# A change to a kernel

A Trainium2 kernel in raw Bass. Each change is traced through the code before it is run; then its result is given, and at the end why.

## The inputs

From the reference program:

~~~python
D_MODEL = 1024
BATCH = 1
SEQ = 1024
DEPTH = 2
N_META = 16
BLOCK = 128
WINDOW = 128
A_HEADS = 8
A_KV_HEADS = 2
A_HEAD_DIM = 64
A_WIDTH = A_HEADS * A_HEAD_DIM
B_HEADS = 8
B_NOPE_DIM = 64
B_ROPE_DIM = 32
B_V_DIM = 64
B_WIDTH = B_HEADS * B_V_DIM
Q_LORA_RANK = 256
KV_LORA_RANK = 128
MIX_WIDTH = A_WIDTH + B_WIDTH
IN_SIZES = (A_WIDTH, A_KV_HEADS * A_HEAD_DIM, A_KV_HEADS * A_HEAD_DIM, A_WIDTH,
            Q_LORA_RANK, KV_LORA_RANK, B_ROPE_DIM, B_WIDTH)
IN_WIDTH = 2 * A_WIDTH + 2 * A_KV_HEADS * A_HEAD_DIM + Q_LORA_RANK + KV_LORA_RANK + B_ROPE_DIM + B_WIDTH
N_BUCKETS = 32
MAX_DISTANCE = 128
ROPE_THETA = 10000.0
EPS = 1e-6
kernel_name = "hymba_swa_mla_hybrid_encoder"
_drawn_inputs = setup_inputs
def setup_inputs(seed: int = 0) -> dict:
    key = jax.random.key(seed)
    ks = jax.random.split(key, 16)
    f32 = jnp.float32
    nrm = lambda k, s, sc: jax.random.normal(k, s, f32) * sc
    gain = lambda k, s: 1.0 + 0.1 * jax.random.normal(k, s, f32)
    return {
        "x": nrm(ks[0], (BATCH, SEQ, D_MODEL), 1.0),
        "meta_tokens": nrm(ks[1], (N_META, D_MODEL), 1.0),
        "rel_bias_table": nrm(ks[2], (N_BUCKETS, A_HEADS), 0.5),
        "norm_in": gain(ks[3], (DEPTH, D_MODEL)),
        "w_in": nrm(ks[4], (DEPTH, D_MODEL, IN_WIDTH), D_MODEL ** -0.5),
        "sink_a": nrm(ks[5], (DEPTH, A_HEADS), 0.5),
        "norm_q_lat": gain(ks[6], (DEPTH, Q_LORA_RANK)),
        "w_uq": nrm(ks[7], (DEPTH, Q_LORA_RANK, B_HEADS * (B_NOPE_DIM + B_ROPE_DIM)), Q_LORA_RANK ** -0.5),
        "norm_kv_lat": gain(ks[8], (DEPTH, KV_LORA_RANK)),
        "w_ukv": nrm(ks[9], (DEPTH, KV_LORA_RANK, B_HEADS * (B_NOPE_DIM + B_V_DIM)), KV_LORA_RANK ** -0.5),
        "norm_out_a": gain(ks[10], (DEPTH, A_WIDTH)),
        "norm_out_b": gain(ks[11], (DEPTH, B_WIDTH)),
        "w_out": nrm(ks[12], (DEPTH, MIX_WIDTH, D_MODEL), MIX_WIDTH ** -0.5),
        "norm_final": gain(ks[13], (D_MODEL,)),
    }
def setup_inputs(seed=0):
    import zlib
    import numpy as np
    out = dict(_drawn_inputs(seed))
    spreads = {}
    factors = {'sink_a': 8.0}
    for name, (base, spread) in spreads.items():
        noise = np.random.default_rng([zlib.crc32(name.encode()), seed]).standard_normal(out[name].shape)
        drawn = base * np.exp(spread * noise) if base else spread * noise
        out[name] = __import__('jax').numpy.asarray(drawn.astype(out[name].dtype))
    for name, factor in factors.items():
        out[name] = (out[name] * factor).astype(out[name].dtype)
    return out
~~~

## The kernel

This version passes the check below. Parts that the changes do not touch are left out, as marked.

~~~python
import numpy as np
import concourse.bass as bass
from concourse import mybir
F32 = mybir.dt.float32
F32R = mybir.dt.float32r
ALU = mybir.AluOpType
ACT = mybir.ActivationFunctionType
AX = mybir.AxisListType
ds = bass.ds
P = 128
D = 1024
KD = D // P
SEQ = 1024
META = 16
L = META + SEQ
DEPTH = 2
NB = SEQ // P
TILES = NB + 1
CH = 348
NC = 3
LP = NC * CH
HEADS = 8
GROUPS = 2
GH = HEADS // GROUPS
DH = 64
ROPE = 32
NOPE = 64
QD = NOPE + ROPE
# ... lines 29 to 32 left out
START = 6
MASKED = -1e30
WTILES = 34
W_LAT, W_HEAD, W_GATE, W_OUT = 6, 10, 18, 26
WIDE = WTILES - 1 - HEADS
MLA_SCALE = float(QD) ** -0.5
COL_K, COL_V, COL_GA, COL_CQ, COL_KR, COL_GB = 512, 640, 768, 1280, 1664, 1696
STATS = 15
ROOTS = 9
# ... lines 42 to 44 left out
def tok(t):
    return (0, META) if t == 0 else (META + P * (t - 1), P)
def kcol(t):
    return 0 if t == 0 else KPAD + P * (t - 1)
def build(nc, tokens_t, rel_bias_table, sinks, gains_in, gains_latent, gains_out, gain_final, w_narrow, w_wide,
          w_heads, rotary, bucket_onehot, identity, out):
    cursor = [16512]
    def sb(name, shape, dt):
        n = int(np.prod(shape[1:])) * 4
        t = nc.alloc_sbuf_tensor_at(name, shape, dt, offset=cursor[0])
        cursor[0] += (n + 31) // 32 * 32
        assert cursor[0] <= nc.sbuf_usable_end, (name, cursor[0])
        return t
    HY = sb("residual_or_outputs", [P, KD, LP], F32)
    UH = sb("act_hi", [P, KD, LP], F32R)
    UL = sb("act_lo", [P, KD, LP], F32R)
    WR = sb("w_raw_tile", [P, KD, P], F32)
    WH = [sb(f"w_hi_{i}", [P, KD, P], F32R) for i in range(2)]
    WL = [sb(f"w_lo_{i}", [P, KD, P], F32R) for i in range(2)]
    IDR = sb("ident", [P, P], F32R)
    GIN = sb("gain_in", [P, DEPTH, KD], F32)
    GLAT = sb("gain_latents", [P, DEPTH, 3], F32)
    GOUT = sb("gain_out", [P, DEPTH, KD], F32)
    GFIN = sb("gain_final", [P, KD], F32)
    EPSC = sb("eps", [P, 1], F32)
    VA = [sb("v_ones_0", [P, TILES, P], F32)]
    MZ = sb("neg_max_cols", [P, QD + TILES], F32R)
# ... lines 72 to 79 left out
    RST = sb("rstd", [P, CH], F32)
# ... lines 81 to 86 left out
    VTW = PW[0:DH].rearrange("p s n -> p (s n)")
    NUM = sb("win_outputs", [P, 512], F32)
    DEN = sb("win_denominators", [P, 512], F32)
    QDUP = sb("win_q_hi_twice", [P, GH, LP], F32R)
    QLO = sb("win_q_lo_negmax", [DH + 1, GH, LP], F32R)
    KS = sb("win_k_hi_over_lo", [P, KPAD + SEQ], F32R)
# ... lines 93 to 99 left out
    MZW = sb("win_neg_max_cols", [P, GH, DH + 1], F32R)
    MX = sb("win_max", [P, GH], F32)
    MX2 = sb("win_max_meta", [P, GH], F32)
    TTS = sb("win_max_scratch", [P, 2, META + 3 * P], F32)
    cursor[0] = base
    LH = sb("latent_hi", [P, 3, LP], F32R)
    LL = sb("latent_lo", [P, 3, LP], F32R)
# ... lines 107 to 114 stand in the diff
    VT = sb("values_t", [P, LP], F32)
    ROT = sb("rotary_table", [P, LP], F32)
# ... lines 117 to 129 stand in the diff
    out_mem = dict(sq=[sb(f"out_squares_{i}", [P, 4, CH], F32) for i in range(NC)],
                   ss=[sb(f"out_square_sums_{i}", [P, CH], F32) for i in range(NC)])
    ps = nc.alloc_psum_tensor("banks", [P, 8, 512], F32)
    hd = nc.dram_tensor("residual_spill", (P, KD, LP), F32, kind="Internal").ap()
# ... lines 134 to 157 left out
    st_sq, st_ss, st_ms, st_rt, st_rst = (sem(n) for n in ("st_sq", "st_ss", "st_ms", "st_rt", "st_rst"))
    u_norm, u_hi, u_lo_dve, u_lo_pool = (sem(n) for n in ("u_norm", "u_hi", "u_lo_dve", "u_lo_pool"))
    n_sq, n_acc = sem("next_squares"), sem("next_sums")
    w_hi, w_split = sem("w_hi"), sem("w_split")
# ... lines 162 to 165 left out
    we_done, we_max, we_neg, we_row, we_evac = (sem(n) for n in ("we_done", "we_max", "we_neg", "we_row", "we_evac"))
    w_out, w_recip, w_norm = sem("w_out"), sem("w_recip"), sem("w_norm")
    lat_done, lat_used, lat_norm, lat_hi, lat_lo = (sem(n) for n in ("lat_done", "lat_used", "lat_norm", "lat_hi", "lat_lo"))
    mla_init = sem("mla_init")
    kr_rot, kr_add, kr_hi, kr_lo = (sem(n) for n in ("kr_rot", "kr_add", "kr_hi", "kr_lo"))
    q_done, q_used, q_add, q_hi, q_lo = (sem(n) for n in ("q_done", "q_used", "q_add", "q_hi", "q_lo"))
    k_done, k_used, k_hi = sem("k_done"), sem("k_used"), sem("k_hi")
    v_done, v_copied = sem("v_done"), sem("v_copied")
    m_est, m_max, m_row, m_evac = sem("m_est"), sem("m_max"), sem("m_row"), sem("m_evac")
# ... lines 175 to 183 left out
    FIRST_TILE = [sum(len(band(i)) for i in range(b)) for b in range(TILES + 1)]
    WS = FIRST_TILE[TILES]
    def three(pe, out_ap, ah, al, bh, bl, start=True, stop=True):
        pe.matmul(out_ap, ah, bh, start=start, stop=False)
        pe.matmul(out_ap, al, bh, start=False, stop=False)
        return pe.matmul(out_ap, ah, bl, start=False, stop=stop)
    def chunk(c):
        return slice(CH * c, CH * (c + 1))
    def key_pieces(c):
        if c == 0:
# ... lines 194 to 199 stand in the diff
        return ((0, 1), (2, 3), (), ())[i] if len(band(b)) < 4 else ((0, 1), (2,), (3,), ())[i]
    block_ctx = nc.Block()
    block = block_ctx.__enter__()
    @block.sync
    def _(sp):
# ... lines 205 to 211 left out
        for dst, src in ((GIN, gains_in), (GLAT, gains_latent), (GOUT, gains_out), (GFIN, gain_final)):
# ... lines 213 to 215 left out
        sp.nop(nofuse=True)
# ... lines 217 to 219 left out
        def weights(n, dst, src):
            sp.wait_ge(w_split, START + n)
            sp.nop(nofuse=True)
            sp.dma_start(dst, src).then_inc(dma_w, 16)
        def wide(l, idx, i):
            weights(WTILES * l + idx, WR[:], w_wide[ds(WIDE * l + i, 1)].rearrange("a p k n -> p (a k) n"))
# ... lines 226 to 228 left out
        with sp.Fori(0, DEPTH) as l:
            def load_bias(g):
# ... lines 231 to 235 left out
                for dst, start, parts, n in (
# ... lines 237 to 245 left out
                    sp.dma_start(dst, skew(g, start, parts, n)).then_inc(dma_bias, 16)
            sp.wait_ge(const_pool, START + 7)
            sp.nop(nofuse=True)
            for g in range(GROUPS):
                wide(l, 3 * g, g)
                wide(l, 3 * g + 1, 2 + 2 * g)
                if g == 0:
                    sp.wait_ge(u_norm, START + 6 * l + 6)
                    sp.nop(nofuse=True)
# ... lines 255 to 263 stand in the diff
            with sp.Fori(0, HEADS) as h:
                weights(WTILES * l + W_HEAD + h, WR[:, 0:3, :],
                        w_heads[ds(8 * l + h, 1)].rearrange("a p k n -> p (a k) n"))
# ... lines 267 to 291 left out
    def _(pool):
# ... lines 293 to 297 left out
        pool.nop(nofuse=True)
        pool.memset(VA[0][0:KM, 0, 0:DH], 0.0).then_inc(const_pool, 1)
        pool.wait_ge(const_pool, START + 4)
        pool.nop(nofuse=True)
        pool.memset(TBL[32:33, :], 1.0).then_inc(const_pool, 1)
        pool.wait_ge(const_pool, START + 5)
        pool.nop(nofuse=True)
# ... lines 305 to 307 left out
        pool.nop(nofuse=True)
        pool.memset(WR[:, :, DH:P], 0.0).then_inc(const_pool, 1)
        def split(n, slot, nk, done, count, cols=P):
# ... lines 311 to 319 left out
        pool.nop(nofuse=True)
        with pool.Fori(0, DEPTH) as l:
            def wsplit(idx, slot, nk, done, count, cols=P):
                split(WTILES * l + idx, slot, nk, done, count, cols)
# ... lines 324 to 335 left out
            for ap, v in ((BTM[0:KM], MASKED), (BM0[:], MASKED), (MZW[:].bitcast(F32), 0.0),
                          (KS[:, 0:KPAD].bitcast(F32), 0.0), (KH1[:, 0:KPAD].bitcast(F32), 0.0)):
                last = pool.memset(ap, v)
# ... lines 339 to 342 left out
            with pool.Fori(0, GROUPS) as g:
# ... lines 344 to 350 left out
                pool.tensor_copy(BM0[SINK_ROW:SINK_ROW + 1, :, :],
                                 sk.unsqueeze(2).broadcast_to([1, GH, META])).then_inc(win_rows, 1)
# ... lines 353 to 355 left out
                split(WTILES * l + 3 * g + 2, 0, KD, wq_done, q0 + 3)
                split(WTILES * l + 3 * g + 3, 0, KD, wq_done, q0 + 9)
                split(WTILES * l + 3 * g + 4, 1, KD, wq_done, q0 + 6)
# ... lines 359 to 370 stand in the diff
                latent_lo(0, c)
            wsplit(W_HEAD, 0, 3, lat_done, 12 * l + 9)
            for c in range(NC):
                latent_lo(1, c)
            pool.wait_ge(lat_lo, START + 6 * l + 6)
            pool.nop(nofuse=True)
            for i in range(2):
                pool.memset(KAH[i][QD:QD + 1, :].bitcast(F32), 1.0)
                last = pool.memset(QH[i][QD:QD + 1, L:LP].bitcast(F32), 0.0)
            last.then_inc(mla_init, 1)
            pool.wait_ge(mla_init, START + 2 * l + 2)
# ... lines 382 to 387 stand in the diff
            wsplit(W_GATE + 1, 1, KD, k_done, 3 * (8 * l + 8))
            pool.wait_ge(m_norm, START + 24 * l + 24)
            pool.nop(nofuse=True)
            def denominators(j, u, half):
                for c in range(NC):
                    pool.wait_ge(st_rt, START + STATS * l + 9 + 3 * half + c + 1)
# ... lines 394 to 408 left out
            for c in range(NC):
# ... lines 410 to 412 left out
                pool.tensor_tensor(UL[:, k, chunk(c)], HY[:, k, chunk(c)], UH[:, k, chunk(c)].bitcast(F32),
                                   ALU.subtract).then_inc(z_pool, 1)
            next_gate_tile(KD - 1, 1)
            with pool.Fori(0, 3) as jp:
                for u in range(2):
                    split(WTILES * l + W_OUT + 2 + 2 * jp + u, u, KD, o_done, 24 * l + 3 * (2 * jp + u + 1))
# ... lines 419 to 426 stand in the diff
        act.wait_ge(const_pool, START + 1)
        act.wait_ge(ones_set, START + 1)
        for c in range(NC):
# ... lines 430 to 433 left out
        with act.Fori(0, DEPTH) as l:
# ... lines 435 to 445 left out
            with act.Fori(0, GROUPS) as g:
# ... lines 447 to 468 left out
                def row(b):
                    a, nq = tok(b)
# ... lines 471 to 481 left out
                for b in range(TILES):
                    nq = tok(b)[1]
                    tiles = band(b)
                    for i, t in enumerate(tiles):
                        X = 2 * WS * l + WS * g + FIRST_TILE[b] + i
# ... lines 487 to 490 left out
                        act.wait_ge(ws_biased, START + X + 1)
                        act.activation(PW[0:rows, s, 0:GH * nq], PW[0:rows, s, 0:GH * nq], ACT.Exp).then_inc(ws_exp, 1)
                        if b > 0 and i == 1:
                            finish(b - 1)
# ... lines 495 to 525 stand in the diff
                    if main:
                        X = 27 * G + s
                        rows = META if s % 9 == 0 else P
                        i = 27 * par + s
                        act.wait_ge(m_s, START + X + 1)
                        act.wait_ge(m_pv, START + X + 1 - PROB_SLOTS)
                        act.activation(P32[i % PROB_SLOTS][0:rows, :], ps[0:rows, 3 + i % 2, 0:CH], ACT.Exp,
                                       scale=MLA_SCALE).then_inc(m_exp, 1)
                    if main and s == 4:
                        max_row(G, 2, par)
                    if not prep:
# ... lines 537 to 558 stand in the diff
                act_head(8 * l + 2 * p + 2, 0, True, True)
            act_head(8 * l + 7, 1, True, False)
            def gate_exp(jp, u):
# ... lines 562 to 592 left out
            with act.Fori(0, KD // 2) as jp:
                for u in range(2):
                    for c in range(NC):
# ... lines 596 to 599 left out
                        act.activation(SQ[0][:, NC * u + c, :], y, ACT.Square).then_inc(n_sq, 1)
        for c in range(NC):
            act.wait_ge(st_rst, START + ROOTS * DEPTH + c)
            roots(STATS * DEPTH + c, D, RT[:])
    @block.vector
    def _(dve):
# ... lines 606 to 612 stand in the diff
            dve.wait_ge(st_rst, START + mr + 1)
            dve.nop(nofuse=True)
        dve.wait_ge(dma_const, 16 * 5)
        dve.tensor_scalar(NSINK[:], SINKS[:], -1.0, None, ALU.mult).then_inc(const_dve, 1)
# ... lines 617 to 620 left out
        def gain(t, l, k):
            return t[:, ds(l, 1), ds(k, 1)].rearrange("p a k -> p (a k)")
        for c in range(NC):
            sums(c, c, c, norm_mem, KD)
        with dve.Fori(0, DEPTH) as l:
# ... lines 626 to 629 left out
            for c in range(NC):
# ... lines 631 to 637 left out
                for k in range(KD):
                    last = dve.scalar_tensor_tensor(U32[c % 2][:, k, :], HY[:, k, chunk(c)], gain(GIN, l, k), RST[:], ALU.mult, ALU.mult)
# ... lines 640 to 642 left out
            with dve.Fori(0, GROUPS) as g:
# ... lines 644 to 690 left out
                def finish(b):
# ... lines 692 to 697 left out
                    for e in blocks:
                        a, nq = tok(e)
                        r0 = DH * (e % 2)
                        for hh in range(2):
                            def part(t):
                                return t[r0:r0 + DH, 0:w].rearrange("p (i h q) -> p i h q", i=2, h=2)[:, :, hh, :]
                            last = dve.tensor_tensor(HY[DH * hh:DH * hh + DH, ds(2 * g, 2), a:a + nq], part(NUM), part(DEN), ALU.mult)
                        last.then_inc(w_norm, 1)
                for b in range(TILES):
                    w = GH * tok(b)[1]
                    tiles = band(b)
                    for i, t in enumerate(tiles):
                        X = 2 * WS * l + WS * g + FIRST_TILE[b] + i
# ... lines 711 to 721 left out
                        dve.tensor_tensor(PW[0:rows, s % 4, 0:w].rearrange("p (h q) -> p h q", h=GH),
                                          ps[0:rows, 3 + s % 2, 0:w].rearrange("p (h q) -> p h q", h=GH), bias, ALU.add).then_inc(ws_biased, 1)
                        for hh in est_heads(b, i):
                            maximum(b + 1, hh)
                        if est_heads(b, i) and est_heads(b, i)[-1] == GH - 1:
                            negate(b + 1)
                        if i == 2 and b % 2 == 1:
                            if b == 1:
# ... lines 730 to 770 stand in the diff
                dve.wait_ge(m_pv, START + 27 * G + 9 * c + 9)
                dve.wait_ge(m_norm, START + C)
                dve.reciprocal(T2[0:DH, :], ps[DH:P, bank, 0:CH]).then_inc(m_recip, 1)
# ... lines 774 to 777 left out
                dve.tensor_tensor(y, ps[0:DH, bank, 0:CH], T2[0:DH, :], ALU.mult).then_inc(m_norm, 1)
            def dve_head(G, par, main, prep, pair, pair_before):
                n = 1 - par
# ... lines 781 to 815 stand in the diff
                dve_head(8 * l + 2 * p + 2, 0, True, True, 5 + p, 4 + p)
            dve_head(8 * l + 7, 1, True, False, 7, 7)
            normalise(8 * l + 7, 1, 2, 7)
# ... lines 819 to 891 left out
    def _(pe):
        def mean_square(m, slot, mem):
            pe.wait_ge(st_ss, START + m + 1)
            pe.wait_ge(st_rt, START + m)
            pe.matmul(ps[:, 7, 0:CH], ONES[:], mem["ss"][slot][:], start=True, stop=True).then_inc(st_ms, 1)
# ... lines 897 to 903 left out
        def project(slot, c, m_cols, nk=KD, src=(UH, UL), k0=0, w_k0=0, bank0=0, last_k_ready=None):
            o = ps[0:m_cols, bank0 + c, 0:CH]
            for k in range(nk):
                if k == nk - 1 and last_k_ready is not None:
                    pe.wait_ge(z_last, START + last_k_ready)
                mm = three(pe, o, WH[slot][:, w_k0 + k, 0:m_cols], WL[slot][:, w_k0 + k, 0:m_cols],
                           src[0][:, k0 + k, chunk(c)], src[1][:, k0 + k, chunk(c)], start=(k == 0), stop=(k == nk - 1))
            return mm
        with pe.Fori(0, DEPTH) as l:
# ... lines 913 to 916 left out
            with pe.Fori(0, GROUPS) as g:
# ... lines 918 to 975 left out
                for x, (b, i) in enumerate(STEPS):
                    a, nq = tok(b)
# ... lines 978 to 983 left out
                    bank = ps[0:r, 3 + x % 2, 0:w].rearrange("p (h q) -> p h q", h=GH)
# ... lines 985 to 992 left out
                    if len(band(b)) == 2 and i == 1:
                        rows(b + 1)
                values(WS - 2)
# ... lines 996 to 1013 stand in the diff
                    c, t = s // 9, s % 9
                    r = META if t == 0 else P
                    bank = 5 + (3 * par + c) % 2
                    if t == 0:
                        pe.wait_ge(m_norm, START + 3 * G + c - 1)
                    pe.wait_ge(m_exp, START + 27 * G + s + 1)
                    pe.matmul(ps[:, bank, 0:CH], VA[par][0:r, t, :], P32[(27 * par + s) % PROB_SLOTS][0:r, :],
                              start=(t == 0), stop=(t == 8)).then_inc(m_pv, 1)
                return values
            def pe_head(h, par, main, prep, values_before):
                G = 8 * l + h
# ... lines 1025 to 1040 stand in the diff
                        c, t = s // 9, s % 9
                        a, r = tok(t)
                        if s == 0:
                            pe.wait_ge(q_lo, START + 3 * G + 3)
                            pe.wait_ge(k_used, START + 3 * G + 3)
                            pe.wait_ge(v_copied, START + 2 * G + 2)
                        if t == 0:
                            pe.wait_ge(m_evac, START + 3 * G + c + 1)
                        buf = (27 * par + s) % 2
                        pe.wait_ge(m_exp, START + X - 1)
                        o = ps[0:r, 3 + buf, 0:CH]
                        pe.matmul(o, KAH[par][:, a:a + r], QH[par][:, chunk(c)], start=True, stop=False)
# ... lines 1053 to 1108 stand in the diff
                pe_head(2 * p + 2, 0, True, True, values_of)
            last_values = pe_head(7, 1, True, False, values_of_head(6, 0))
            for s in range(27 - LAG, 27):
                last_values(s)
            def gate(jp, u):
                pe.wait_ge(w_split, START + WTILES * l + W_GATE + 2 * jp + u + 1)
# ... lines 1115 to 1159 left out
    wide = [keys_values, w_in[:, :, 0:512], w_in[:, :, COL_CQ:COL_CQ + 384], w_in[:, :, COL_GA:COL_GA + 512],
            w_in[:, :, COL_GB:COL_GB + 512], w_out]
# ... lines 1162 to 1210 left out
~~~

## The check

Each version is built for the chip and then run in the instruction-level simulator with its race detector on. The run must end, and the outputs must be finite and agree with the reference within bounds. A version can fail by a data race, a semaphore race, a deadlock, NaN or inf, wrong values, a read of memory that it has not written, or a refusal by the build. The simulator fills memory that was never written with NaN and refuses most reads of bytes that still belong to an earlier tile.

## Change 1, to the kernel above

~~~diff
--- before.py
+++ after.py
@@ -107,8 +107,10 @@
     KAH = [sb(f"k_hi_{i}", [QD + 1, LP], F32R) for i in range(2)]
     KAL = [sb(f"k_lo_{i}", [QD, LP], F32R) for i in range(2)]
     q_base = cursor[0]
-    QH = [sb(f"q_hi_{i}", [QD + 1, LP], F32R) for i in range(2)]
-    QL = [sb(f"q_lo_{i}", [QD, LP], F32R) for i in range(2)]
+    QH, QL = [], []
+    for i in range(2):
+        QH.append(sb(f"q_hi_{i}", [QD + 1, LP], F32R))
+        QL.append(sb(f"q_lo_{i}", [QD, LP], F32R))
     p_base = cursor[0]
     P32 = [sb(f"probs_{i}", [P, CH], F32) for i in range(PROB_SLOTS)]
     VA.append(sb("v_ones_1", [P, TILES, P], F32))
@@ -117,13 +119,13 @@
     T1 = sb("rotated", [QD, CH], F32)
     T2 = sb("recip_and_rotated", [QD, CH], F32)
     cursor[0] = q_base
+    LSS = [sb(f"lat_square_sums_{i}", [P, CH], F32) for i in range(NC)]
     LAT = sb("latents", [P, 3, LP], F32)
-    LRT = sb("lat_root", [P, CH], F32)
-    LRST = sb("lat_rstd", [P, CH], F32)
     assert cursor[0] <= p_base
     cursor[0] = p_base
-    lat_mem = dict(sq=[sb(f"latent_squares_{i}", [P, 2, CH], F32) for i in range(NC)],
-                   ss=[VT[:, CH * c:CH * (c + 1)] for c in range(NC)], rt=LRT, rst=LRST)
+    LSQ = [sb(f"latent_squares_{i}", [P, 2, CH], F32) for i in range(2)]
+    lat_mem = dict(sq=LSQ, ss=LSS, rt=sb("lat_root", [P, CH], F32), rst=sb("lat_rstd", [P, CH], F32))
+    LRST = lat_mem["rst"]
     cursor[0] = base
     GE = [sb(f"gate_{i}", [P, CH], F32) for i in range(2 * NC)]
     ROOTY = sb("root_outputs", [P, 2, LP], F32)
@@ -194,6 +196,7 @@
             return [(0, META, 0), (META, CH - META, KPAD)]
         n = min(CH, L - CH * c)
         return [(0, n, CH * c - META + KPAD)]
+    LATENT = ((slice(0, 1), slice(2, 3)), (slice(1, 3), slice(0, 2)))
     def est_heads(b, i):
         if b == NB:
             return ()
@@ -255,9 +258,10 @@
                     sp.dma_start(hd[:, :, :], HY[:]).then_inc(dma_spill, 16)
                 wide(l, 3 * g + 2, 3 + 2 * g)
                 load_bias(g)
-            for i in range(3):
-                wide(l, W_LAT + i, 6 + i)
-            weights(WTILES * l + W_LAT + 3, WR[:, :, 0:2 * ROPE], w_narrow[ds(l, 1)].rearrange("a p k n -> p (a k) n"))
+            wide(l, W_LAT, 8)
+            weights(WTILES * l + W_LAT + 1, WR[:, :, 0:2 * ROPE], w_narrow[ds(l, 1)].rearrange("a p k n -> p (a k) n"))
+            wide(l, W_LAT + 2, 6)
+            wide(l, W_LAT + 3, 7)
             sp.wait_ge(w_norm, START + 18 * l + 18)
             sp.nop(nofuse=True)
             sp.dma_start(ROT[:], rotary[:, :]).then_inc(dma_rot, 16)
@@ -359,12 +363,12 @@
             pool.wait_ge(w_norm, START + 18 * l + 18)
             pool.nop(nofuse=True)
             wsplit(W_LAT + 2, 0, KD, lat_done, 12 * l + 3)
-            wsplit(W_LAT + 3, 1, KD, lat_done, 12 * l + 6, 2 * ROPE)
+            wsplit(W_LAT + 3, 1, KD, lat_done, 12 * l + 6)
             def latent_lo(i, c):
-                k = slice(0, 2) if i == 0 else slice(2, 3)
+                src, dst = LATENT[i]
                 pool.wait_ge(lat_hi, START + 6 * l + 3 * i + c + 1)
                 pool.nop(nofuse=True)
-                pool.tensor_tensor(LL[:, k, chunk(c)], LAT[:, k, chunk(c)], LH[:, k, chunk(c)].bitcast(F32),
+                pool.tensor_tensor(LL[:, dst, chunk(c)], LAT[:, src, chunk(c)], LH[:, dst, chunk(c)].bitcast(F32),
                                    ALU.subtract).then_inc(lat_lo, 1)
             pool.memset(VA[1][:, :, DH:P], 1.0).then_inc(mla_init, 1)
             for c in range(NC):
@@ -382,6 +386,8 @@
             pool.nop(nofuse=True)
             wsplit(W_HEAD + 1, 1, 3, lat_done, 12 * l + 12)
             with pool.Fori(0, 3) as p:
+                pool.wait_ge(q_done, START + 3 * (8 * l + 2 * p + 1))
+                pool.nop(nofuse=True)
                 wsplit(W_HEAD + 2 * p + 2, 0, 3, k_done, 3 * (8 * l + 2 * p + 1))
                 wsplit(W_HEAD + 2 * p + 3, 1, 3, k_done, 3 * (8 * l + 2 * p + 2))
             wsplit(W_GATE, 0, KD, k_done, 3 * (8 * l + 7))
@@ -419,8 +425,9 @@
     @block.scalar
     def _(act):
         def squares(m, slot, src, mem, n):
-            act.wait_ge(st_ss, START + m - NC + 1)
-            act.activation(mem["sq"][slot][:, 0:n, :], src, ACT.Square).then_inc(st_sq, 1)
+            slots = len(mem["sq"])
+            act.wait_ge(st_ss, START + m - slots + 1)
+            act.activation(mem["sq"][slot % slots][:, 0:n, :], src, ACT.Square).then_inc(st_sq, 1)
         def roots(m, width, out_ap):
             act.wait_ge(st_ms, START + m + 1)
             act.activation(out_ap, ps[:, 7, 0:CH], ACT.Sqrt, bias=EPSC[:], scale=1.0 / width).then_inc(st_rt, 1)
@@ -495,31 +502,65 @@
                     if len(tiles) == 2:
                         row(b + 1)
                 finish(NB)
-            def latent_hi(i, c):
-                k = slice(0, 2) if i == 0 else slice(2, 3)
-                act.wait_ge(lat_norm, START + 6 * l + 3 * i + c + 1)
-                act.activation(LH[:, k, chunk(c)], LAT[:, k, chunk(c)], ACT.Copy).then_inc(lat_hi, 1)
-            m = STATS * l + 3
-            for c in range(NC):
-                act.wait_ge(lat_used, START + 9 * l + 3 + c + 1)
-                squares(m + c, c, LAT[:, 0:2, chunk(c)], lat_mem, 2)
-            for c in range(NC):
-                act.wait_ge(st_rst, START + ROOTS * l + 3 + c)
-                roots(m + c, 256, LRT[:])
-                act.wait_ge(lat_used, START + 9 * l + 6 + c + 1)
-                squares(m + 3 + c, c, LAT[:, 2:3, chunk(c)], lat_mem, 1)
-                latent_hi(0, c)
-            for c in range(NC):
-                act.wait_ge(st_rst, START + ROOTS * l + 6 + c)
-                roots(m + 3 + c, 128, LRT[:])
-                act.wait_ge(kr_add, START + 3 * l + c + 1)
-                act.activation(KAH[0][NOPE:QD, chunk(c)], T1[NOPE:QD, :], ACT.Copy)
-                act.activation(KAH[1][NOPE:QD, chunk(c)], T1[NOPE:QD, :], ACT.Copy).then_inc(kr_hi, 1)
-                latent_hi(1, c)
             def max_row(G, r, slot):
                 a, n = ((0, 400), (400, 384), (784, 256))[r]
                 act.wait_ge(m_row, START + 3 * G + r + 1)
                 act.activation(QH[slot][QD:QD + 1, a:a + n], ps[QD:QD + 1, 7, 0:n], ACT.Copy).then_inc(m_evac, 1)
+            def latent_out(i, tile, c):
+                act.wait_ge(lat_done, START + 12 * l + 3 * tile + c + 1)
+                act.activation(LAT[:, i, chunk(c)], ps[:, c, 0:CH], ACT.Copy).then_inc(lat_used, 1)
+            def latent_squares(i, c):
+                act.wait_ge(lat_used, START + 9 * l + 6 * i + c + 1)
+                squares(STATS * l + 3 + 3 * i + c, c, LAT[:, LATENT[i][0], chunk(c)], lat_mem, i + 1)
+            def latent_roots(i, c):
+                act.wait_ge(st_rst, START + ROOTS * l + 3 + 3 * i + c)
+                roots(STATS * l + 3 + 3 * i + c, (128, 256)[i], lat_mem["rt"][:])
+            def latent_hi(i, c):
+                act.wait_ge(lat_norm, START + 6 * l + 3 * i + c + 1)
+                act.activation(LH[:, LATENT[i][1], chunk(c)], LAT[:, LATENT[i][0], chunk(c)], ACT.Copy).then_inc(lat_hi, 1)
+            def q_hi_part(G, slot, c):
+                act.wait_ge(q_add, START + 3 * G + c + 1)
+                act.activation(QH[slot][0:QD, chunk(c)], T1[:], ACT.Copy).then_inc(q_hi, 1)
+            def k_hi_part(G, slot, c):
+                act.wait_ge(k_done, START + 3 * G + c + 1)
+                act.activation(KAH[slot][0:NOPE, chunk(c)], ps[0:NOPE, c, 0:CH], ACT.Copy)
+                act.activation(VT[0:DH, chunk(c)], ps[NOPE:P, c, 0:CH], ACT.Copy).then_inc(k_hi, 1)
+            def v_out(G, slot, meta):
+                act.wait_ge(v_done, START + 2 * G + 1 + meta)
+                if meta:
+                    act.activation(VA[slot][0:META, 0, 0:DH], ps[0:META, 7, 0:DH], ACT.Copy).then_inc(v_copied, 1)
+                else:
+                    act.activation(VA[slot][:, 1:9, 0:DH], ps[:, 7, :].rearrange("p (t d) -> p t d", d=DH), ACT.Copy).then_inc(v_copied, 1)
+            act.wait_ge(w_norm, START + 18 * l + 18)
+            for c in range(NC):
+                latent_out(0, 0, c)
+                latent_squares(0, c)
+            for c in range(NC):
+                latent_roots(0, c)
+                act.wait_ge(kr_add, START + 3 * l + c + 1)
+                act.activation(KAH[0][NOPE:QD, chunk(c)], T1[NOPE:QD, :], ACT.Copy)
+                act.activation(KAH[1][NOPE:QD, chunk(c)], T1[NOPE:QD, :], ACT.Copy).then_inc(kr_hi, 1)
+                latent_hi(0, c)
+            for c in range(NC):
+                latent_out(1, 2, c)
+            for c in range(NC):
+                latent_out(2, 3, c)
+                latent_squares(1, c)
+            latent_roots(1, 0)
+            latent_hi(1, 0)
+            for c in range(NC):
+                k_hi_part(8 * l, 0, c)
+            latent_roots(1, 1)
+            latent_hi(1, 1)
+            latent_roots(1, 2)
+            q_hi_part(8 * l, 0, 0)
+            latent_hi(1, 2)
+            v_out(8 * l, 0, False)
+            q_hi_part(8 * l, 0, 1)
+            v_out(8 * l, 0, True)
+            q_hi_part(8 * l, 0, 2)
+            max_row(8 * l, 0, 0)
+            max_row(8 * l, 1, 0)
             def act_head(G, par, main, prep):
                 n = 1 - par
                 for s in range(27):
@@ -537,22 +578,16 @@
                         continue
                     if s in (1, 3, 5):
                         c = s // 2
-                        act.wait_ge(q_add, START + 3 * (G + 1) + c + 1)
-                        act.activation(QH[n][0:QD, chunk(c)], T1[:], ACT.Copy).then_inc(q_hi, 1)
+                        q_hi_part(G + 1, n, c)
                     if s in (4, 6, 8):
                         c = s // 2 - 2
-                        act.wait_ge(k_done, START + 3 * (G + 1) + c + 1)
-                        act.activation(KAH[n][0:NOPE, chunk(c)], ps[0:NOPE, c, 0:CH], ACT.Copy)
-                        act.activation(VT[0:DH, chunk(c)], ps[NOPE:P, c, 0:CH], ACT.Copy).then_inc(k_hi, 1)
+                        k_hi_part(G + 1, n, c)
                     if s == 10:
-                        act.wait_ge(v_done, START + 2 * (G + 1) + 1)
-                        act.activation(VA[n][:, 1:9, 0:DH], ps[:, 7, :].rearrange("p (t d) -> p t d", d=DH), ACT.Copy).then_inc(v_copied, 1)
+                        v_out(G + 1, n, False)
                     if s == 13:
-                        act.wait_ge(v_done, START + 2 * (G + 1) + 2)
-                        act.activation(VA[n][0:META, 0, 0:DH], ps[0:META, 7, 0:DH], ACT.Copy).then_inc(v_copied, 1)
+                        v_out(G + 1, n, True)
                     if s in (21, 26):
                         max_row(G + 1, 0 if s == 21 else 1, n)
-            act_head(8 * l - 1, 1, False, True)
             act_head(8 * l, 0, True, True)
             with act.Fori(0, 3) as p:
                 act_head(8 * l + 2 * p + 1, 1, True, True)
@@ -606,7 +641,7 @@
         def sums(m, mq, slot, mem, n):
             dve.wait_ge(st_sq, START + mq + 1)
             dve.wait_ge(st_ms, START + m - NC + 1)
-            dve.tensor_reduce(mem["ss"][slot][:], mem["sq"][slot][:, 0:n, :].rearrange("p k n -> p n k"), AX.X, ALU.add).then_inc(st_ss, 1)
+            dve.tensor_reduce(mem["ss"][slot][:], mem["sq"][slot % len(mem["sq"])][:, 0:n, :].rearrange("p k n -> p n k"), AX.X, ALU.add).then_inc(st_ss, 1)
         def rstd(m, mr, mem):
             dve.wait_ge(st_rt, START + m + 1)
             dve.reciprocal(mem["rst"][:], mem["rt"][:]).then_inc(st_rst, 1)
@@ -730,41 +765,67 @@
                                 dve.wait_ge(dma_spill, 16 * (l + 1))
                             finish(b - 1)
                 finish(NB)
-            def latent_out(i, c):
-                dve.wait_ge(lat_done, START + 12 * l + 3 * i + c + 1)
-                dve.tensor_copy(LAT[:, i, chunk(c)], ps[:, c, 0:CH]).then_inc(lat_used, 1)
+            def latent_sums(i, c):
+                sums(STATS * l + 3 + 3 * i + c, 12 * l + 3 + 3 * i + c, c, lat_mem, i + 1)
             def latent_norm(i, c):
                 dve.wait_ge(lat_norm, START + 6 * l + 3 * i + c)
                 rstd(STATS * l + 3 + 3 * i + c, ROOTS * l + 3 + 3 * i + c, lat_mem)
-                for k in ((0, 1), (2,))[i]:
-                    last = dve.scalar_tensor_tensor(LAT[:, k, chunk(c)], LAT[:, k, chunk(c)], gain(GLAT, l, k), LRST[:],
+                for row, k in (((0, 2),), ((1, 0), (2, 1)))[i]:
+                    last = dve.scalar_tensor_tensor(LAT[:, row, chunk(c)], LAT[:, row, chunk(c)], gain(GLAT, l, k), LRST[:],
                                                     ALU.mult, ALU.mult)
                 last.then_inc(lat_norm, 1)
-            m, mq = STATS * l + 3, 12 * l + 3
-            for i in range(2):
-                for c in range(NC):
-                    latent_out(i, c)
-                    if i == 1 and c > 0:
-                        sums(m + c - 1, mq + c - 1, c - 1, lat_mem, 2)
-            sums(m + 2, mq + 2, 2, lat_mem, 2)
-            for c in range(NC):
-                latent_out(2, c)
-                latent_norm(0, c)
-                sums(m + 3 + c, mq + 3 + c, c, lat_mem, 1)
+            def rotate_q(G, c, bank):
+                dve.wait_ge(q_done, START + 3 * G + c + 1)
+                dve.wait_ge(q_lo, START + 3 * G + c)
+                dve.tensor_tensor(T1[:], ps[0:QD, bank, 0:CH], ROT[0:QD, chunk(c)], ALU.mult)
+                dve.tensor_tensor(T2[NOPE:QD, :], ps[QD:P, bank, 0:CH], ROT[QD:P, chunk(c)], ALU.mult).then_inc(q_used, 1)
+                dve.wait_ge(q_used, START + 3 * G + c + 1)
+                dve.tensor_tensor(T1[NOPE:QD, :], T1[NOPE:QD, :], T2[NOPE:QD, :], ALU.add).then_inc(q_add, 1)
+            def q_lo_part(G, slot, c):
+                dve.wait_ge(q_hi, START + 3 * G + c + 1)
+                dve.tensor_tensor(QL[slot][0:QD, chunk(c)], T1[:], QH[slot][0:QD, chunk(c)].bitcast(F32), ALU.subtract).then_inc(q_lo, 1)
+            def k_lo_part(G, slot, c):
+                dve.wait_ge(k_hi, START + 3 * G + c + 1)
+                dve.tensor_tensor(KAL[slot][0:NOPE, chunk(c)], ps[0:NOPE, c, 0:CH],
+                                  KAH[slot][0:NOPE, chunk(c)].bitcast(F32), ALU.subtract).then_inc(k_used, 1)
+            def estimated_max(G, j):
+                nq = tok(j)[1]
+                dve.wait_ge(m_est, START + 9 * G + j + 1)
+                if j == 0:
+                    dve.wait_ge(m_row, START + 3 * G)
+                dve.tensor_reduce(MZ[0:nq, QD + j:QD + j + 1], ps[0:nq, 0:3, 0:CH], AX.XY, ALU.max, negate=True).then_inc(m_max, 1)
+            for c in range(NC):
+                latent_sums(0, c)
             dve.wait_ge(dma_rot, 16 * (l + 1))
             for c in range(NC):
-                dve.wait_ge(lat_done, START + 12 * l + 9 + c + 1)
+                dve.wait_ge(lat_done, START + 12 * l + 3 + c + 1)
                 dve.wait_ge(kr_lo, START + 3 * l + c)
                 dve.tensor_tensor(T1[NOPE:QD, :], ps[0:ROPE, c, 0:CH], ROT[NOPE:QD, chunk(c)], ALU.mult)
                 dve.tensor_tensor(T2[NOPE:QD, :], ps[ROPE:2 * ROPE, c, 0:CH], ROT[QD:P, chunk(c)], ALU.mult).then_inc(kr_rot, 1)
                 dve.wait_ge(kr_rot, START + 3 * l + c + 1)
                 dve.tensor_tensor(T1[NOPE:QD, :], T1[NOPE:QD, :], T2[NOPE:QD, :], ALU.add).then_inc(kr_add, 1)
-                latent_norm(1, c)
+                latent_norm(0, c)
                 dve.wait_ge(kr_hi, START + 3 * l + c + 1)
                 for i in range(2):
                     last = dve.tensor_tensor(KAL[i][NOPE:QD, chunk(c)], T1[NOPE:QD, :], KAH[0][NOPE:QD, chunk(c)].bitcast(F32), ALU.subtract)
                 last.then_inc(kr_lo, 1)
             dve.wait_ge(kr_lo, START + 3 * l + 3)
+            latent_sums(1, 0)
+            latent_sums(1, 1)
+            latent_norm(1, 0)
+            latent_sums(1, 2)
+            latent_norm(1, 1)
+            for c in range(NC):
+                k_lo_part(8 * l, 0, c)
+            rotate_q(8 * l, 0, 3)
+            latent_norm(1, 2)
+            q_lo_part(8 * l, 0, 0)
+            for c in range(NC):
+                if c > 0:
+                    rotate_q(8 * l, c, 3 + c)
+                    q_lo_part(8 * l, 0, c)
+                for j in range(3 * c, 3 * c + 3):
+                    estimated_max(8 * l, j)
             def normalise(G, par, c, pair):
                 C = 3 * G + c
                 bank = 5 + (3 * par + c) % 2
@@ -781,35 +842,19 @@
                 for s in range(27):
                     if prep and s in (0, 2, 4):
                         c = s // 2
-                        dve.wait_ge(q_done, START + 3 * (G + 1) + c + 1)
-                        dve.wait_ge(q_lo, START + 3 * (G + 1) + c)
-                        dve.tensor_tensor(T1[:], ps[0:QD, c, 0:CH], ROT[0:QD, chunk(c)], ALU.mult)
-                        dve.tensor_tensor(T2[NOPE:QD, :], ps[QD:P, c, 0:CH], ROT[QD:P, chunk(c)], ALU.mult).then_inc(q_used, 1)
-                        dve.wait_ge(q_used, START + 3 * (G + 1) + c + 1)
-                        dve.tensor_tensor(T1[NOPE:QD, :], T1[NOPE:QD, :], T2[NOPE:QD, :], ALU.add).then_inc(q_add, 1)
+                        rotate_q(G + 1, c, c)
                     if prep and s in (1, 3, 5):
                         c = s // 2
-                        dve.wait_ge(q_hi, START + 3 * (G + 1) + c + 1)
-                        dve.tensor_tensor(QL[n][0:QD, chunk(c)], T1[:], QH[n][0:QD, chunk(c)].bitcast(F32), ALU.subtract).then_inc(q_lo, 1)
+                        q_lo_part(G + 1, n, c)
                     if prep and s in (4, 6, 8):
                         c = s // 2 - 2
-                        dve.wait_ge(k_hi, START + 3 * (G + 1) + c + 1)
-                        dve.tensor_tensor(KAL[n][0:NOPE, chunk(c)], ps[0:NOPE, c, 0:CH],
-                                          KAH[n][0:NOPE, chunk(c)].bitcast(F32), ALU.subtract).then_inc(k_used, 1)
+                        k_lo_part(G + 1, n, c)
                     if prep and s >= 10 and s % 2 == 0:
-                        j = s // 2 - 5
-                        nq = tok(j)[1]
-                        dve.wait_ge(m_est, START + 9 * (G + 1) + j + 1)
-                        if j == 0:
-                            dve.wait_ge(m_row, START + 3 * (G + 1))
-                        dve.tensor_reduce(MZ[0:nq, QD + j:QD + j + 1], ps[0:nq, 0:3, 0:CH], AX.XY, ALU.max,
-                                          negate=True).then_inc(m_max, 1)
+                        estimated_max(G + 1, s // 2 - 5)
                     if main and s == 3 and pair_before is not None:
                         normalise(G - 1, n, 2, pair_before)
                     if main and s in (13, 22):
                         normalise(G, par, s // 9 - 1, pair)
-            dve.wait_ge(lat_lo, START + 6 * l + 6)
-            dve_head(8 * l - 1, 1, False, True, None, None)
             dve_head(8 * l, 0, True, True, 4, None)
             with dve.Fori(0, 3) as p:
                 dve_head(8 * l + 2 * p + 1, 1, True, True, 4 + p, 4 + p)
@@ -996,18 +1041,80 @@
                 values(WS - 1)
             for i in range(4):
                 pe.wait_ge(w_split, START + WTILES * l + W_LAT + i + 1)
-                if i == 2:
-                    pe.wait_ge(we_evac, START + 18 * l + 18)
                 for c in range(NC):
                     if i == 0:
                         pe.wait_ge(we_max, START + 4 * (18 * l + 18))
+                    elif i == 2:
+                        pe.wait_ge(kr_rot, START + 3 * l + c + 1)
                     else:
-                        pe.wait_ge(lat_used, START + 9 * l + 3 * (i - 1) + c + 1)
-                    project(i % 2, c, P if i < 3 else 2 * ROPE).then_inc(lat_done, 1)
-                    if i >= 2:
-                        mean_square(STATS * l + 3 * (i - 1) + c, c, lat_mem)
+                        pe.wait_ge(lat_used, START + 9 * l + (0, 0, 0, 3)[i] + c + 1)
+                    project(i % 2, c, 2 * ROPE if i == 1 else P).then_inc(lat_done, 1)
+                    if i == 1:
+                        if c == 0:
+                            pe.wait_ge(we_evac, START + 18 * l + 18)
+                        mean_square(STATS * l + 3 + c, c, lat_mem)
+                    if i == 3 and c > 0:
+                        mean_square(STATS * l + 6 + c - 1, c - 1, lat_mem)
+            def q_product(N, slot, c, bank0):
+                project(slot, c, P, 2, (LH, LL), 0, 0, bank0=bank0).then_inc(q_done, 1)
+            def kv_product(N, slot, c):
+                three(pe, ps[:, c, 0:CH], WH[slot][:, 2, :], WL[slot][:, 2, :], LH[:, 2, chunk(c)], LL[:, 2, chunk(c)]).then_inc(k_done, 1)
+            def transpose_v(N, meta):
+                if meta:
+                    pe.wait_ge(v_copied, START + 2 * N + 1)
+                    pe.nop(nofuse=True)
+                else:
+                    pe.wait_ge(m_evac, START + 3 * N)
+                    pe.wait_ge(k_hi, START + 3 * N + 3)
+                for t in (0,) if meta else range(1, TILES):
+                    a, r = tok(t)
+                    o = ps[0:r, 7, DH * (t - 1):DH * t] if t else ps[0:META, 7, 0:DH]
+                    mm = pe.matmul(o, VT[0:DH, a:a + r], IDR[0:DH, 0:DH].bitcast(F32), start=True, stop=True)
+                mm.then_inc(v_done, 1)
+            def estimated_scores(N, slot, j):
+                a, r = tok(j)
+                pe.wait_ge(m_max, START + 9 * N + j)
+                for c, k0 in enumerate((0, CH, L - CH)):
+                    mm = pe.matmul(ps[0:r, c, 0:CH], QH[slot][0:QD, a:a + r], KAH[slot][0:QD, k0:k0 + CH], start=True, stop=True)
+                mm.then_inc(m_est, 1)
+            def max_rows(N, r, slot):
+                tiles = ((0, 1, 2, 3), (4, 5, 6), (7, 8))[r]
+                pe.wait_ge(m_max, START + 9 * N + tiles[-1] + 1)
+                pe.wait_ge(m_evac, START + 3 * N + r)
+                o = 0
+                for j in tiles:
+                    nq = tok(j)[1]
+                    mm = pe.matmul(ps[0:QD + 1, 7, o:o + nq], MZ[0:nq, j:j + QD + 1], IDR[0:nq, 0:nq], start=True, stop=True)
+                    o += nq
+                mm.then_inc(m_row, 1)
+            N = 8 * l
+            pe.wait_ge(w_split, START + WTILES * l + W_HEAD + 1)
             pe.wait_ge(lat_lo, START + 6 * l + 3)
-            pe.wait_ge(kr_rot, START + 3 * l + 3)
+            for c in range(NC):
+                pe.wait_ge(lat_used, START + 9 * l + 6 + c + 1)
+                kv_product(N, 0, c)
+            mean_square(STATS * l + 8, 2, lat_mem)
+            pe.wait_ge(lat_lo, START + 6 * l + 4)
+            q_product(N, 0, 0, 3)
+            pe.wait_ge(st_rt, START + STATS * l + 9)
+            transpose_v(N, False)
+            pe.wait_ge(lat_lo, START + 6 * l + 5)
+            q_product(N, 0, 1, 3)
+            transpose_v(N, True)
+            pe.wait_ge(k_used, START + 3 * N + 3)
+            pe.wait_ge(kr_lo, START + 3 * l + 3)
+            for c in range(NC):
+                pe.wait_ge(q_hi, START + 3 * N + c + 1)
+                for j in range(3 * c, 3 * c + 3):
+                    estimated_scores(N, 0, j)
+                    if j == 2:
+                        pe.wait_ge(lat_lo, START + 6 * l + 6)
+                        q_product(N, 0, 2, 3)
+                if c == 1:
+                    pe.wait_ge(v_copied, START + 2 * N + 2)
+                    max_rows(N, 0, 0)
+            max_rows(N, 1, 0)
+            pe.wait_ge(mla_init, START + 2 * l + 2)
             def values_of_head(h, par):
                 G = 8 * l + h
                 def values(s):
@@ -1025,16 +1132,6 @@
                 values = values_of_head(h, par)
                 n = 1 - par
                 N = G + 1
-                def mrow(H, r, slot):
-                    tiles = ((0, 1, 2, 3), (4, 5, 6), (7, 8))[r]
-                    pe.wait_ge(m_max, START + 9 * H + tiles[-1] + 1)
-                    pe.wait_ge(m_evac, START + 3 * H + r)
-                    o = 0
-                    for j in tiles:
-                        nq = tok(j)[1]
-                        mm = pe.matmul(ps[0:QD + 1, 7, o:o + nq], MZ[0:nq, j:j + QD + 1], IDR[0:nq, 0:nq], start=True, stop=True)
-                        o += nq
-                    mm.then_inc(m_row, 1)
                 for s in range(27):
                     if main:
                         X = 27 * G + s
@@ -1053,56 +1150,35 @@
                         pe.matmul(o, KAL[par][:, a:a + r], QH[par][0:QD, chunk(c)], start=False, stop=False)
                         pe.matmul(o, KAH[par][0:QD, a:a + r], QL[par][:, chunk(c)], start=False, stop=True).then_inc(m_s, 1)
                     if main and s == 3:
-                        mrow(G, 2, par)
+                        max_rows(G, 2, par)
                     if prep:
                         if s == 0:
                             pe.wait_ge(w_split, START + WTILES * l + W_HEAD + h + 2)
                         if s in (0, 2, 4):
                             c = s // 2
                             pe.wait_ge(m_max, START + 9 * N)
-                            project(n, c, P, 2, (LH, LL), 0, 0).then_inc(q_done, 1)
+                            q_product(N, n, c, 0)
                         if s in (3, 5, 7):
                             c = (s - 3) // 2
                             pe.wait_ge(q_used, START + 3 * N + c + 1)
-                            if s == 3 and not main:
-                                pe.wait_ge(lat_lo, START + 6 * l + 6)
-                            o = ps[:, c, 0:CH]
-                            three(pe, o, WH[n][:, 2, :], WL[n][:, 2, :], LH[:, 2, chunk(c)], LL[:, 2, chunk(c)]).then_inc(k_done, 1)
+                            kv_product(N, n, c)
                         if s in (9, 12):
-                            if s == 9:
-                                pe.wait_ge(m_evac, START + 3 * N)
-                                pe.wait_ge(k_hi, START + 3 * N + 3)
-                            else:
-                                pe.wait_ge(v_copied, START + 2 * N + 1)
-                                pe.nop(nofuse=True)
-                            for t in range(1, TILES) if s == 9 else (0,):
-                                a, r = tok(t)
-                                o = ps[0:r, 7, DH * (t - 1):DH * t] if t else ps[0:META, 7, 0:DH]
-                                mm = pe.matmul(o, VT[0:DH, a:a + r], IDR[0:DH, 0:DH].bitcast(F32), start=True, stop=True)
-                            mm.then_inc(v_done, 1)
+                            transpose_v(N, s == 12)
                         if s >= 10 and s % 2 == 0:
                             j = s // 2 - 5
-                            a, r = tok(j)
                             if j == 0:
                                 pe.wait_ge(k_used, START + 3 * N + 3)
-                                if not main:
-                                    pe.wait_ge(kr_lo, START + 3 * l + 3)
-                                    pe.wait_ge(mla_init, START + 2 * l + 2)
-                            pe.wait_ge(m_max, START + 9 * N + j)
-                            for c, k0 in enumerate((0, CH, L - CH)):
-                                mm = pe.matmul(ps[0:r, c, 0:CH], QH[n][0:QD, a:a + r], KAH[n][0:QD, k0:k0 + CH], start=True, stop=True)
-                            mm.then_inc(m_est, 1)
+                            estimated_scores(N, n, j)
                         if s == 20:
                             pe.wait_ge(v_copied, START + 2 * N + 2)
-                            mrow(N, 0, n)
+                            max_rows(N, 0, n)
                         if s == 26:
-                            mrow(N, 1, n)
+                            max_rows(N, 1, n)
                     if main and s >= LAG:
                         values(s - LAG)
                     elif main and values_before is not None:
                         values_before(27 + s - LAG)
                 return values
-            pe_head(-1, 1, False, True, None)
             values_of = pe_head(0, 0, True, True, None)
             with pe.Fori(0, 3) as p:
                 values_of = pe_head(2 * p + 1, 1, True, True, values_of_head(2 * p, 0))
~~~

### Trace

1. Hunks in order.
 - Allocation: QH/QL are interleaved; LSS and LAT overlay `q_base`; two LSQ slots plus rt and rst overlay `p_base`.
 - LATENT: source and destination row slices.
 - SP: latent tile order becomes 8, narrow, 6, 7.
 - Pool: the column count is dropped, `latent_lo` uses LATENT, and a `q_done` wait is added before the head splits.
 - `squares`/`sums`: slot modulo the list length.
 - ACT: takes over `latent_out` and a hand-ordered prologue for head 8l.
 - DVE: new prologue; loses the `lat_lo` 6 wait.
 - PE: new latent loop and prologue with q products in banks 3 to 5; `pe_head(-1)` goes.

2. Space. One QH or QL is 1044*4 = 4176, padded to 4192; four make 16768. LSS is 3*1408 = 4224 and LAT is 12528 padded to 12544, 16768 together, so `assert cursor[0] <= p_base` holds with equality. At `p_base` the new set is 2*2784 + 2*1408 = 8384 bytes. The old set took 3*2784 = 8352. PROB_SLOTS is not printed, but five slots (7040) would have put the old third square buffer on VA[1]'s ones columns, set by Pool; the passing code implies at least six, 8448 bytes. The new set therefore stays clear of VA[1].

3. Overlay lifetimes, relative bytes. QH0 is 0-4176, QL0 4192-8368, QH1 8384-12560, QL1 12576-16752. LSS[2] is 2816-4208. LAT rows start at 4224, 8400 and 12576. Can `q_hi_part(8 * l, 0, 0)` overwrite LSS before PE reads it? `q_add` follows `q_done`, whose product PE issues after `mean_square(STATS * l + 8, 2, lat_mem)`; the Trainium skill says matmuls complete in program order. LSS is dead. QL0 covers LAT row 0, last read by `latent_lo(0, c)`; PE waits `lat_lo` 6l+3 before any q product, so DVE inherits that. Rows 1 and 2, still live in `latent_norm(1, 2)`, lie under QH1 and QL1, first written for head 1, after PE's `mla_init` wait, which follows `lat_lo` 6l+6. Pool's QH1 memset at 12544 also waits for that value.

4. First writes. LAT, LSQ and VT lie over window buffers. ACT now waits `w_norm` 18l+18 before `latent_out`; DVE's first LSS write follows ACT's `st_sq`. That wait takes the place of the waits that DVE had already passed when it wrote LAT.

5. Two square slots. `squares` waits `st_ss >= START + m - 1`. For m=6 (slot 0) that is 15l+5, covering sums m=3 and 4, yet slot 0 was last read by sums m=5. Is this a write-after-read race? Before m=6 ACT ran `roots` for m=5, which waits `st_ms` 15l+6; that mean square waited `st_ss` 15l+6. The read is finished. m=7 waits 15l+6 and m=8 waits 15l+7, covering their predecessors m=4 and m=6. With three buffers the old formula is unchanged.

6. Rows and weights. Wide index 8 is the KV latent (2 + 4 tiles precede CQ's 6, 7, 8). LATENT[0] sends row 0 to LH row 2 with gain 2 and width 128; LATENT[1] sends rows 1:3 to 0:2 with gains 0 and 1 and width 256. The narrow tile is index 7, split at g=1 by `3 * g + 4` into slot 1 over all columns. Are columns 64:128 unwritten? They hold the preceding wide tile, and PE uses 64 columns. Slots alternate 0,1,0,1; the guards 12l+3, 6, 9, 12 name the last user of each slot. Head 0 now finishes k before q, so `k_done` alone would free slot 0 early; the added `q_done` wait 3*(8l+2p+1) closes this.

7. Latent banks. Tile 1 in bank c waits `lat_used` 9l+c+1, tile 2 waits `kr_rot` 3l+c+1, tile 3 waits 9l+4+c, and k products wait 9l+7+c. ACT increments `lat_used` nine times in that order. Bank 7's first mean square follows `we_evac`, and each later one waits `st_rt`.

8. Phase 0 progress. PE's mean square 4 waits `st_rt` 15l+4, from ACT's `latent_roots(0, 0)`. ACT then waits `kr_add` 3l+1; DVE reaches it from the finished bank-0 product of tile 1. DVE does `latent_norm(0, 0)` before waiting `kr_hi`, while ACT does the KAH copies before `latent_hi`; no cycle.

9. Phase 1 progress. Mean square 7 needs roots 6, which ACT reaches after all three squares. Mean square 8 needs `st_rt` 15l+8, that is roots(1,1), after `k_hi_part` three times; PE issues all k products before that mean square. `latent_sums(1, 2)` precedes `latent_norm(1, 1)` on DVE, so its sum is ready. Q product 0 needs `lat_lo` 6l+4 from `latent_hi(1, 0)`, already issued by ACT. Can ACT's `q_hi_part` 0 and DVE's `latent_norm(1, 2)` block each other? DVE rotates first, then normalises on `st_rt` 15l+9, which ACT posted before `q_hi_part`. No cycle.

10. Middle of the prologue. PE's meta transpose waits `v_copied` 2N+1; ACT posts it after `latent_hi(1, 2)`, which needs only DVE's norm. Scores 0 to 2 then need `q_hi` 1, `k_used` and `kr_lo`. DVE's three maxima precede `rotate_q(..., 1, 4)`; PE's q product 1 was issued before them. Q product 2 follows score 2 in bank 5, matching `3 + c`. Scores 3-5 reach column 656, within chunk 1's 696; the last three need `q_hi` 3.

11. Bank 7 and the end. The value transpose waits `st_rt` 15l+9, after the final root has read the bank. `max_rows` 0 follows both V copies, and row 1 waits `m_evac` 3N+1, posted by ACT after `q_hi_part` 2; that needs q product 2, already issued. Score step 0 waits `q_lo` 3G+3, hence all reads of banks 3 to 5 are over before scores and values reuse them.

12. Rotations. The K rotary's T1 and T2 are released by DVE's `kr_lo` 3l+3 wait before `rotate_q`; ACT's T1 reads precede `kr_hi`. Each later `rotate_q` waits `q_lo` of the chunk before. Max rows write partition 96 at 0:784 first, while Pool's memset owns 1040:1044. The removed DVE `lat_lo` wait is replaced by the PE route of step 3.

13. Forecast: no certain or possible fault was found. The riskiest new access is QH0/QL0 written over LSS and LAT row 0 while phase 1 is still running; `pe.wait_ge(lat_lo, START + 6 * l + 3)` and the issue of mean square 8 ahead of q product 0 close it. The version is expected to pass; the remaining doubt lies in the lines left out and the dense ordering.

Verdict before the run: it passes the check (chance of passing: 88 in 100).

### Result

The version passed the check.

## Why change 1 passed

A near version failed with a data race:

~~~text
RaceCondition: Single-core race (core 0)
WRITE(w_hi_0_53) without proper synchronization with prior op READ(w_hi_0_53) which is PE instruction #1201, but this WRITE is only synchronized with PE instructions through #1174.
Prior Instruction I-6347 :  PE Matmult out=[dt.float32@banks_set+2560:[[4096, 128], [1, 348]]] in=[dt.float32r@latent_lo_99_set+696:[[3132, 128], [1, 348]], dt.float32r@w_hi_0_53_set:[[1024, 128], [1, 128]]] start_tensor_calc=False stop_tensor_calc=False tile_size=(128, 128) tile_position=(0, 0) 
Current Instruction I-890 :  PL TensorCopy out=[dt.float32r@w_hi_0_53_set:[[1024, 128], [1, 384]]] in=[dt.float32@w_raw_tile_52_set:[[1024, 128], [1, 384]]]  update:S[w_hi]++1
~~~

From that version to this one:

~~~diff
--- before.py
+++ after.py
@@ -387,4 +387,6 @@
             wsplit(W_HEAD + 1, 1, 3, lat_done, 12 * l + 12)
             with pool.Fori(0, 3) as p:
+                pool.wait_ge(q_done, START + 3 * (8 * l + 2 * p + 1))
+                pool.nop(nofuse=True)
                 wsplit(W_HEAD + 2 * p + 2, 0, 3, k_done, 3 * (8 * l + 2 * p + 1))
                 wsplit(W_HEAD + 2 * p + 3, 1, 3, k_done, 3 * (8 * l + 2 * p + 2))
~~~

The easiest place to break is `w_hi_0`, the slot holding head 0's weights. The new PE prologue issues `kv_product(N, 0, c)` for all three chunks before the first `q_product`. Pool refills slot 0 at p = 0 with `wsplit(W_HEAD + 2 * p + 2, 0, 3, k_done, ...)`, whose count 3*(8l+1) = 24l+3 is met once those three products end. Nothing in that count covers q.

The added `pool.wait_ge(q_done, START + 3 * (8 * l + 2 * p + 1))` asks for head 0's three q products too. The `k_done` guard still matters at p = 1 and 2, where q precedes k.

The near version lacks that wait. Its message names this pair: a Pool TensorCopy of 384 columns into `w_hi_0`, and a matmul reading `w_hi_0`. The matmul writes banks+2560, which is bank 5 (2560/512), from `latent_lo`+696, which is chunk 2: the first k tile of `q_product(N, 0, 2, 3)`.

Its numbers fit. Pool was ordered through #1174, likely the end of q product 0, inherited through `lat_hi`: Pool waits for ACT's `latent_hi(1, 2)`, which ACT runs after `q_hi_part(8 * l, 0, 0)`. Then, counting matmuls alone and not the `pe.nop`, 8 transposes, 6 matmuls of q product 1, 1 meta transpose, 9 score matmuls and 3 more give 27, and 1174 + 27 = 1201.

The rule comes from the message and the Trainium skill's overview of engines: engines are ordered only by semaphores. Neither version was run on a chip.

The trace in hindsight. The forecast was right. Step 6 decided it: "Head 0 now finishes k before q, so `k_done` alone would free slot 0 early; the added `q_done` wait 3*(8l+2p+1) closes this." The near run shows exactly that. One phrase of step 3 is not exact: "QL0 covers LAT row 0" misses the last 32 bytes of that row (4224-8400 against 4192-8368), and the last 16 of them lie under QH1, which is written there only later, so the conclusion stands. Step 2's "at least six" probability slots rests on `PROB_SLOTS`, which is left out. The pass bears out, for the simulator, that inference about `VA[1]` and settles the doubt of step 13 about the dense ordering of steps 9 to 11. The last step names the QH0/QL0 overlay as the riskiest access; the near run shows another place that needed its own wait.

To carry over. When a change reverses the order of two groups of matmuls that read one weight slot, check that the refill waits for whichever group now ends last, on the first trip as well as the later ones.
